# A change to a kernel

A Trainium2 kernel in Tile. Each change is traced through the code before it is run; then its result is given, and at the end why.

## The inputs

From the reference program:

~~~python
D_MODEL = 1024
BATCH = 1
SEQ = 512
DEPTH = 1
CHUNK = 64
HEAD_DIM = 64
N_HEADS_FOX = 8
N_HEADS_CHUNK = 8
WIDTH_FOX = N_HEADS_FOX * HEAD_DIM
WIDTH_CHUNK = N_HEADS_CHUNK * HEAD_DIM
LEFT_CHUNKS = 8
BAND_CHUNKS = LEFT_CHUNKS + 1
REL_CLIP = 128
Q_BLOCK = 128
D_FF = 2816
CONV_WIDTH = 3
LN_EPS = 1e-5
N_MOD = 6
PROJ_SIZES = (WIDTH_FOX, WIDTH_FOX, WIDTH_FOX, N_HEADS_FOX,
              WIDTH_CHUNK, WIDTH_CHUNK, WIDTH_CHUNK, D_MODEL, D_MODEL)
PROJ_COLS = sum(PROJ_SIZES)
DEPTH_2 = 2
N_MIXERS = 2
N_META = 16
N_HEADS = 16
QK_NOPE_DIM = 64
QK_ROPE_DIM = 32
QK_HEAD_DIM = QK_NOPE_DIM + QK_ROPE_DIM
V_HEAD_DIM = 64
Q_LORA_RANK = 384
KV_LORA_RANK = 256
ROPE_THETA = 10000.0
POOL_WINDOWS = (2, 4, 8, 16)
N_POOL_GROUPS = len(POOL_WINDOWS)
POOL_GROUP_DIM = D_MODEL // N_POOL_GROUPS
NORM_EPS = 1e-6
N_MLA_LAYERS = len(range(0, DEPTH_2, N_MIXERS))
N_POOL_LAYERS = DEPTH_2 - N_MLA_LAYERS
_drawn_inputs = setup_inputs
def setup_inputs(seed=0):
    out = dict(first_inputs(seed))
    for name, value in second_inputs(seed + 1).items():
        if name != "x":
            out[name + "_2"] = value
    return out
def setup_inputs(seed=0):
    import zlib
    import numpy as np
    out = dict(_drawn_inputs(seed))
    spreads = {}
    factors = {'rel_bias': 2.98, 'conv_b': 5.038, 'b_ada': 2.886, 'ffn_conv_b_2': 5.217}
    for name, (base, spread) in spreads.items():
        noise = np.random.default_rng([zlib.crc32(name.encode()), seed]).standard_normal(out[name].shape)
        drawn = base * np.exp(spread * noise) if base else spread * noise
        out[name] = __import__('jax').numpy.asarray(drawn.astype(out[name].dtype))
    for name, factor in factors.items():
        out[name] = (out[name] * factor).astype(out[name].dtype)
    return out
~~~

## The kernel

This version passes the check below. Parts that the changes do not touch are left out, as marked.

~~~python
import numpy as np
import concourse.bacc as bacc
import concourse.bass as bass
import concourse.tile as tile
from concourse import mybir
from concourse.bass_utils import run_bass_kernel_spmd
from concourse.masks import make_identity
F32 = mybir.dt.float32
F32R = mybir.dt.float32r
AF = mybir.ActivationFunctionType
ALU = mybir.AluOpType
PSUM = bass.MemoryType.PSUM
P = 128
D = 1024
KT = 8
T1 = 512
META = 16
T2 = META + T1
D_FF = 2816
NG = D_FF // P
PARTS = ((0, 8), (8, 16), (16, 22))
NEG = -1e30
POS = 1e30
TT_ = 106
QT = tuple((i * TT_, min(T2, (i + 1) * TT_)) for i in range(5))
SLOT = 530
C_QA, C_KA, C_VA, C_F, C_QC, C_KC, C_VC, C_GA, C_GC = 0, 512, 1024, 1536, 1544, 2056, 2568, 3080, 4104
def _sm_layout():
    entries = [
        ("b_ada", 48), ("cw1", 132), ("cb1", 44), ("ln1_g", 8), ("ln1_b", 8), ("ln2_g", 8), ("ln2_b", 8),
        ("mpre", 16), ("mpost", 16), ("fpre", 16), ("fpost", 16), ("qn", 3), ("kvn", 2), ("pscale", 8),
        ("cw2", 264), ("cb2", 88), ("b_f", 8), ("sgn", 1),
    ]
    off, o = {}, 0
    for n, w in entries:
        off[n] = o
        o += w
    return off, o
SM_OFF, SM_N = _sm_layout()
def _cols(v):
    v = np.asarray(v).reshape(-1)
    return np.ascontiguousarray(v.reshape(-1, P).T)
def _tiles(w):
    k, m = w.shape
    return np.ascontiguousarray(w.reshape(k // P, P, m // P, P).transpose(2, 1, 0, 3).reshape(m // P, P, k))
def _rhs(w, c):
    k, m = w.shape
    n = (k // P) // c
    return np.ascontiguousarray(w.reshape(n, c, P, m).transpose(0, 2, 1, 3).reshape(n, P, c * m))
def _pair(t, n):
    a, p, c = t.shape
    return np.ascontiguousarray(t.reshape(a // n, n, p, c).transpose(0, 2, 1, 3).reshape(a // n, p, n * c))
def pack(inputs):
# ... lines 54 to 70 left out
    a["wout"] = _tiles(g["w_out"][0])
    def ffn(nm, up, down):
        t = _tiles(up)
        a[nm + "u"] = np.ascontiguousarray(t.reshape(2, NG, P, D).transpose(1, 0, 2, 3).reshape(2 * NG, P, D))
        for i, (lo, hi) in enumerate(PARTS):
            a[f"{nm}d{i}"] = _tiles(down[lo * P:hi * P])
    ffn("f0", g["w_up"][0], g["w_down"][0])
    ffn("f1", g["ffn_w_up_2"][0], g["ffn_w_down_2"][0])
    ffn("f2", g["ffn_w_up_2"][1], g["ffn_w_down_2"][1])
    dq = g["mla_w_dqkv_2"][0]
    x1, x2 = dq[:, 640:656], dq[:, 656:672]
    a["wdq"] = _tiles(np.concatenate([dq[:, :640], x1, x2, x2, x1, x1, x2, x2, x1], 1))
    uq = g["mla_w_uq_2"][0].reshape(384, 16, 96)
    cols = [uq[:, 2 * p:2 * p + 2, :64].reshape(384, P) for p in range(8)]
    rope = [uq[:, 8 * i:8 * i + 8, 64 + 16 * j:80 + 16 * j].reshape(384, P) for i in range(2) for j in range(2)]
    a["wuqr"] = _pair(_tiles(np.concatenate(rope, 1)), 2)
    a["wuqn"] = _pair(_tiles(np.concatenate(cols, 1)), 2)
    ukv = g["mla_w_ukv_2"][0].reshape(256, 16, P)
    a["wukn"] = _pair(_tiles(np.ascontiguousarray(ukv[:, :, :64]).reshape(256, 1024)), 2)
    a["wukv"] = np.concatenate([_rhs(np.ascontiguousarray(ukv[:, 4 * i:4 * i + 4, 64:]).reshape(256, 256), 2) for i in range(4)], 0)
    a["wo"] = _tiles(g["mla_w_o_2"][0])
    a["wpool"] = np.stack([_pair(_tiles(g["pool_w_group_2"][0, i]), 2)[0] for i in range(4)], 0)
    rel = g["rel_bias"][0]
    p_, f_ = np.arange(P)[:, None], np.arange(512)[None, :]
    idx = np.clip(p_ - f_ + 384, -128, 128) + 128
    bt = rel[:, idx]
    bt[:, :64, 448:] = NEG
    a["bt"] = np.ascontiguousarray(bt)
    cw = lambda v: np.concatenate([_cols(v[j]) for j in range(3)], 1)
    both = lambda n: np.concatenate([_cols(g[n][i]) for i in range(2)], 1)
    sgn = np.ones((P, 1), np.float32)
    sgn[32:48] = -1.0
    parts = [
# ... lines 104 to 108 left out
    ]
    a["sm"] = np.ascontiguousarray(np.concatenate(parts, 1))
    assert a["sm"].shape == (P, SM_N)
    s_, c_ = np.arange(P)[:, None], np.arange(552)[None, :]
# ... lines 113 to 116 left out
    a["rope"] = np.ascontiguousarray(
        np.stack([np.tile(np.cos(ang).T, (8, 1)), np.tile(np.sin(ang).T, (8, 1))], 1).astype(np.float32))
    return a
class Kern:
    ATT = ("mm",)
    WIDE = ("mm", "s", "mm", "s", "mm")
    def __init__(self, nc, tc, a, out, stop=None, dbg=None):
        self.nc, self.tc, self.a, self.out = nc, tc, a, out
        self.stop, self.dbg = stop, dbg
    def slot2(self, tag, nm):
        return self.pool.tile([P, 2, SLOT], F32R, tag=tag, name=nm, bufs=self.nbuf[tag])
    def slotf2(self, tag, nm):
        return self.pool.tile([P, 2, SLOT], F32, tag=tag, name=nm, bufs=self.nbuf[tag])
    def slot(self, tag, nm, dt=F32):
        return self.pool.tile([P, SLOT], dt, tag=tag, name=nm, bufs=self.nbuf[tag])
    def small(self, nm, n=1):
        return self.pool.tile([P, n], F32, tag=f"sml{n}", name=nm, bufs={1: 24, 16: 6}.get(n, 2))
    def ps(self, tag="mm", nm="ps"):
        return self.psum.tile([P, 512], F32, tag=tag, name=nm, bufs=self.nbank[tag])
    def smc(self, name, i=0):
        o = SM_OFF[name] + i
        return self.sm[:, o:o + 1]
    def load(self, out, in_):
        return self.nc.sync.dma_start(out=out, in_=in_)
    def weights(self, src, tag=None):
        nc, n = self.nc, src.shape[-1]
        raw = self.pool.tile([P, 1040], F32, tag="raw", name="raw", bufs=self.nbuf["raw"])
        self.load(raw[:, :n], src)
        if tag:
            hi, lo = (self.slot2(tag, nm).rearrange("p a b -> p (a b)") for nm in ("whx", "wlx"))
        else:
            hi = self.pool.tile([P, 1040], F32R, tag="whi", name="whi", bufs=self.nbuf["whi"])
            lo = self.pool.tile([P, 1040], F32R, tag="wlo", name="wlo", bufs=self.nbuf["wlo"])
        nc.scalar.activation(out=hi[:, :n], in_=raw[:, :n], func=AF.Copy)
        nc.vector.tensor_tensor(out=lo[:, :n], in0=raw[:, :n], in1=hi[:, :n].bitcast(F32), op=ALU.subtract)
        return hi, lo
    def mm(self, out, lhsT, rhs, start, stop):
        self.nc.tensor.matmul(out, lhsT=lhsT, rhs=rhs, start=start, stop=stop)
    def mm3(self, outs, w, off, x, cols, start, stop):
        hi, lo = w
        for i, (l, r) in enumerate(((hi, 0), (hi, 1), (lo, 0))):
            for o, (c0, c1) in zip(outs, cols):
                self.mm(o[:, :c1 - c0], l[:, off:off + P], x[:, r, c0:c1], start and i == 0, stop and i == 2)
    def next_tag(self):
        self.cyc = self.cyc[1:] + self.cyc[:1]
        return self.cyc[-1]
    def gemm(self, w, xs, cols, off=0):
        outs = [self.ps(self.next_tag()) for _ in cols]
        for k, x in enumerate(xs):
            self.mm3(outs, w, off + k * P, x, cols, k == 0, k == len(xs) - 1)
        return outs
    def gemm_group(self, ws, xs, cols, offs=None):
        outs = [[self.ps(self.next_tag()) for _ in cols] for _ in ws]
        for k, x in enumerate(xs):
            for i, (w, o) in enumerate(zip(ws, outs)):
                self.mm3(o, w, (offs[i] if offs else 0) + k * P, x, cols, k == 0, k == len(xs) - 1)
        return outs
    def split(self, hl, src, c0, c1, src0=None, ph=slice(None)):
        nc = self.nc
        s = src
        nc.scalar.activation(out=hl[ph, 0, c0:c1], in_=s, func=AF.Copy)
        nc.vector.tensor_tensor(out=hl[ph, 1, c0:c1], in0=s, in1=hl[ph, 0, c0:c1].bitcast(F32), op=ALU.subtract)
    def total(self, tiles, c0, c1):
        out = self.ps("pt")
        for i, t in enumerate(tiles):
            self.mm(out[:, :c1 - c0], self.ones, t[:, c0:c1], i == 0, i == len(tiles) - 1)
        return out
    @staticmethod
    def subs(n):
        k = 1
        while n % k or n // k > P:
            k += 1
        return k, n // k
    def rstd(self, tiles, c0, c1, width, eps):
        nc = self.nc
        n = c1 - c0
        k, r = self.subs(n)
        ps = self.ps("o")
        for j in range(k):
            for i, t in enumerate(tiles):
                self.mm(ps[:r, j:j + 1], t[:, c0 + j * r:c0 + (j + 1) * r], self.ones[:, :1], i == 0, i == len(tiles) - 1)
        v = self.small("rv", 16)
        nc.vector.tensor_scalar(out=v[:r, :k], in0=ps[:r, :k], scalar1=1.0 / width, scalar2=eps, op0=ALU.mult, op1=ALU.add)
        nc.gpsimd.tensor_tensor(out=v[:r, :k], in0=v[:r, :k], in1=self.nhalf[:r].to_broadcast([r, k]), op=ALU.pow)
        dg = self.slot("T", "dg")
        out = self.ps("pt")
        self.spread(v, dg, out, k, r)
        return out
    def build(self):
        nc, tc, a = self.nc, self.tc, self.a
        from contextlib import ExitStack
        with ExitStack() as ctx:
            self.pool = ctx.enter_context(tc.tile_pool(name="main", bufs=1))
            self.psum = ctx.enter_context(tc.tile_pool(name="psum", bufs=1, space=PSUM))
            self.nbuf = {"raw": 3, "whi": 3, "wlo": 3, "H": 8, "A": 10, "O": 8, "V": 6, "P": 7, "T": 7}
            self.nbank = {"mm": 3, "s": 2, "pt": 2, "o": 1}
            self.cyc = self.ATT
            self.consts()
            self.block1()
            if self.stop in ("mix", "x1", "b1"):
                return
            self.block2()
    def consts(self):
        nc, a = self.nc, self.a
        self.sm = self.pool.tile([P, SM_N], F32, tag="sm", name="sm")
        self.mask = self.pool.tile([P, 552], F32, tag="mask", name="mask")
        self.ident = self.pool.tile([P, P], F32, tag="ident", name="ident")
        self.ones = self.pool.tile([P, P], F32, tag="ones", name="ones")
        self.nhalf = self.pool.tile([P, 1], F32, tag="nhalf", name="nhalf")
        nc.gpsimd.memset(self.ones, 1.0)
        nc.gpsimd.memset(self.nhalf, -0.5)
        make_identity(nc, self.ident)
    def mod_col(self, i, plus_one):
        nc = self.nc
        raw = self.pool.tile([P, 1040], F32, tag="raw", name="araw", bufs=self.nbuf["raw"])
        self.load(raw[:, :D], self.a["wada"][i])
        acc = self.mods[:, i:i + 1]
        junk = self.pool.tile([P, 1040], F32, tag="wlo", name="junk", bufs=self.nbuf["wlo"])
        nc.vector.tensor_tensor_reduce(out=junk[:, :D], in0=raw[:, :D], in1=self.cond, op0=ALU.mult, op1=ALU.add,
                                       scale=1.0, scalar=0.0, accum_out=acc)
        nc.vector.tensor_scalar(out=acc, in0=acc, scalar1=self.smc("b_ada", i), scalar2=1.0 if plus_one else 0.0,
                                op0=ALU.add, op1=ALU.add)
    def mod(self, grp, j):
        i = grp * 8 + j
        return self.mods[:, i:i + 1]
    def ln_start(self):
        self.ls = [self.slot("T", f"ls{i}") for i in range(3)]
    def ln_accum(self, x, m, c0, c1):
# ... lines 245 to 247 left out
        cs = slice(c0, c1)
        def sq(q):
            t = s2[:, cs]
            if q:
                t = self.slot("P", "lq")[:, :n]
            nc.scalar.activation(out=t, in_=x[q][:, cs], func=AF.Square)
            if q:
                nc.gpsimd.tensor_tensor(out=s2[:, cs], in0=s2[:, cs], in1=t, op=ALU.add)
# ... lines 256 to 272 left out
    def ln_finish(self, s1, s2, c0, c1, shift=None):
# ... lines 274 to 276 left out
        ps = self.ps("o")
# ... lines 278 to 292 left out
        dg = self.slot("T", "dg")
        out = self.ps("pt")
        self.spread(v, dg, out, 2 * k, r)
        return out
    def spread(self, v, dg, out, k, r):
        nc = self.nc
        nc.vector.tensor_tensor(out=dg[:r, :k * r].rearrange("p (k t) -> p k t", k=k),
                                in0=self.ident[:r, :r].unsqueeze(1).to_broadcast([r, k, r]),
                                in1=v[:r, :k].unsqueeze(2).to_broadcast([r, k, r]), op=ALU.mult)
        self.mm(out[:, :k * r], self.ones[:r, :], dg[:r, :k * r], True, True)
    def sumsq(self, tiles, c0, c1):
        nc = self.nc
        acc = self.slot("T", "sqa")
        for i, t in enumerate(tiles):
            if i == 0:
                nc.scalar.activation(out=acc[:, c0:c1], in_=t[:, c0:c1], func=AF.Square)
                continue
            q = self.slot("P", "sq")
            nc.scalar.activation(out=q[:, c0:c1], in_=t[:, c0:c1], func=AF.Square)
            nc.vector.tensor_tensor(out=acc[:, c0:c1], in0=acc[:, c0:c1], in1=q[:, c0:c1], op=ALU.add)
        return [acc]
    def block1(self):
        nc, a = self.nc, self.a
        cols = ((0, T1),)
        xp = [self.slotf2("O", f"x{i}") for i in range(4)]
        x = [xp[i // 2][:, i % 2, :] for i in range(8)]
        self.mods = self.pool.tile([P, 48], F32, tag="mods", name="mods")
# ... lines 320 to 330 left out
        for c0 in (0, 256):
# ... lines 332 to 335 left out
        mm = [self.ps(), self.ps(), self.ps(), self.ps('pt')]
# ... lines 337 to 356 left out
        st = {"fq0": fq}
        def f_qk(nm, i):
            pair[nm] = self.qkproj(i)
        def f_va1():
            vs["a1"], fl = self.vproj([a["wva1"][0], a["wva1"][1]], 260, "a1", 1)
            st["fq1"] = self.fox_f(fl, 1)
        def f_vc(i):
            vs[f"c{i}"], _ = self.vproj([a["wvc"][2 * i], a["wvc"][2 * i + 1]], 256, f"c{i}", None)
        fill = {0: lambda: f_qk("a2", 0), 1: f_va1, 2: lambda: f_qk("a3", 1), 4: lambda: f_qk("c0", 2), 5: lambda: f_vc(0),
                6: lambda: f_qk("c1", 3), 8: lambda: f_qk("c2", 4), 10: lambda: f_qk("c3", 5), 9: lambda: f_vc(1)}
        def stage_a(i):
            br, h = ("a", i) if i < 8 else ("c", i - 8)
            qk = pair[f"{br}{h // 2}"]
            if br == "a":
                return self.head_scores(qk, h % 2, st[f"fq{h // 4}"], 32 * (h % 4))
            bt = self.slot("T", "bt")
            self.load(bt[:, :512], a["bt"][h])
            nc.gpsimd.tensor_scalar(out=bt[:, :512], in0=bt[:, :512], scalar1=-1.0, scalar2=None, op0=ALU.mult)
            return self.head_scores(qk, h % 2, bt=bt)
        gates = {}
        def gate(m):
            gates[m] = mg = self.slotf2("A", "mg")
            for e in range(2):
                w = self.weights(a["wgate"][2 * m + e])
                g = self.gemm(w, h, cols)[0]
                nc.scalar.activation(out=mg[:, e, :T1], in_=g, func=AF.Copy)
        for m, i in enumerate((11, 12, 13, 14)):
            fill[i] = lambda m=m: gate(m)
        pr = {0: stage_a(0)}
        of = None
# ... lines 387 to 430 left out
        V, C, F = self.lnv, self.lnc, self.lnf
        def sums(t, c0, q0, n, j):
            for blk in range(2):
                o = stats[c0 // 256][:, :12].rearrange("p (q b) -> p b q", b=2)[:, blk, q0:q0 + n]
                self.mm(o, t[:, blk * P:blk * P + P], V[:, j, q0:q0 + n] if n > 1 else self.ones[:, :1], False, q0 == 5 and blk == 1)
# ... lines 436 to 438 left out
            def take(q):
                nc.vector.tensor_tensor(out=x[q][:, cs], in0=x[q][:, cs], in1=pv[:, cs], op=ALU.add)
                for i in range(2):
                    t = self.slot("P", "lq")[:, :n] if q else qacc[:, i, cs]
                    nc.scalar.activation(out=t, in_=x[q][:, cs], func=AF.Square, scale=self.smc("ln1_g", q) if i else 1.0)
                    if q:
                        (nc.vector if q == 7 else nc.gpsimd).tensor_tensor(out=qacc[:, i, cs], in0=qacc[:, i, cs], in1=t, op=ALU.add)
                sums(x[q][:, cs], c0, 0, 4, q)
                if q == 7:
                    for i in range(2):
                        sums(qacc[:, i, cs], c0, 4 + i, 1, 0)
# ... lines 450 to 458 left out
        def fin_mix(m, outs, cs):
            for g, (c0, c1) in zip(outs, cs):
                nc.vector.scalar_tensor_tensor(out=x[m][:, c0:c1], in0=g[:, :c1 - c0], scalar=self.mod(2, m), in1=x[m][:, c0:c1],
                                               op0=ALU.mult, op1=ALU.add)
                for h0 in range(c0, c1, 256):
                    accum(m, h0, h0 + 256)
        def pre_mix(m):
            if m % 2 == 0:
                t = xpair[m // 2][:, :, :T1]
                self.load(t, a["xT"][m * P:(m + 2) * P].rearrange("(a p) t -> p a t", p=P))
                nc.scalar.activation(out=t, in_=t, func=AF.Copy, scale=alpha)
# ... lines 470 to 472 left out
            t = self.ps("pt")
# ... lines 474 to 478 left out
        def norm_mix(c0, c1):
# ... lines 480 to 510 left out
            R = self.small("R", 4)
            tt(out=R[:, :2], in0=r, in1=r2, op=ALU.mult)
            dg = self.slot("T", "dg")
            rp = self.ps("pt")
# ... lines 515 to 518 left out
            tp = self.ps("pt")
# ... lines 520 to 529 left out
                br = self.ps("pt")
# ... lines 531 to 537 left out
            dg, rp = self.slot("T", "dg"), self.ps("pt")
# ... lines 539 to 543 left out
        def fin(m, outs, cs):
            f = self.facc[m]
            for g, (c0, c1) in zip(outs, cs):
                nc.vector.tensor_tensor(out=f[:, c0:c1], in0=g[:, :c1 - c0], in1=f[:, c0:c1], op=ALU.add)
                nc.vector.scalar_tensor_tensor(out=x[m][:, c0:c1], in0=f[:, c0:c1], scalar=self.mod(5, m), in1=x[m][:, c0:c1],
                                               op0=ALU.mult, op1=ALU.add)
                self.ln_accum(x, m, c0, c1)
        def pre_up(g):
            if 2 <= g < 10:
                self.mod_col(38 + g, True)
                t = x[g - 2][:, :T1]
                nc.gpsimd.tensor_tensor(out=t, in0=t, in1=rdt[:, 0, :T1], op=ALU.mult)
                nc.gpsimd.tensor_tensor(out=t, in0=t, in1=rdt[:, 1, :T1], op=ALU.subtract)
                nc.gpsimd.tensor_scalar(out=t, in0=t, scalar1=self.lnab[:, g - 2:g - 1], scalar2=self.lnab[:, 6 + g:7 + g],
                                        op0=ALU.mult, op1=ALU.add)
            if g == 12:
                self.ln_start()
        def pre_fin():
            xn = [self.slotf2("O", f"xd{i}") for i in range(4)]
            self.X = X = [xn[i // 2][:, i % 2, :] for i in range(8)]
            self.hn = [self.slot2("H", f"a{j}") for j in range(8)]
            self.S2, self.R2 = self.slot("T", "S2"), self.slot("T", "R2")
            self.mla_prefetch()
        def norm_out(c0, c1):
            n = c1 - c0
            X = self.X
# ... lines 570 to 581 left out
                self.pre_tile(m, "mpre", 0, b0, b1)
# ... lines 583 to 587 left out
    def ln_features(self):
# ... lines 589 to 591 left out
        tile_ = lambda nm, *sh: self.pool.tile([P, *sh], F32, tag=nm, name=nm)
        self.lnv, self.lnf, self.lnc, self.lnab = tile_("lnv", 8, 6), tile_("lnf", 8, 4), tile_("lnc", 4), tile_("lnab", 16)
        V, F = self.lnv, self.lnf
# ... lines 595 to 598 left out
        ps = self.ps("o")
# ... lines 600 to 613 left out
        ps = self.ps("o")
        self.mm(ps[:, :4], self.ones, k[:, 2:6], True, True)
        nc.vector.tensor_copy(out=self.lnc, in_=ps[:, :4])
        sc, sh = self.mods[:, 32:40], self.mods[:, 24:32]
        tt(out=F[:, :, 0], in0=g, in1=sc, op=ALU.mult)
        tt(out=F[:, :, 1], in0=bc, in1=sc, op=ALU.mult)
        nc.vector.tensor_copy(out=F[:, :, 2], in_=sc)
        nc.vector.tensor_copy(out=F[:, :, 3], in_=sh)
        ts(out=self.lnab[:, :8], in0=g, scalar1=2.0 ** 0.25, scalar2=None, op0=ALU.mult)
        ts(out=self.lnab[:, 8:], in0=b, scalar1=2.0 ** 0.25, scalar2=None, op0=ALU.mult)
    def pre_tile(self, j, gname, gi, c0, c1):
        nc = self.nc
        g = self.smc(gname, gi + j)
        xs, h, n = self.X[j][:, c0:c1], self.hn[j], c1 - c0
        nc.scalar.activation(out=h[:, 0, c0:c1], in_=xs, func=AF.Copy, scale=g)
        nc.vector.scalar_tensor_tensor(out=h[:, 1, c0:c1], in0=xs, scalar=g, in1=h[:, 0, c0:c1].bitcast(F32),
                                       op0=ALU.mult, op1=ALU.subtract)
        q = self.slot("P", "q")[:, :n] if j else self.S2[:, c0:c1]
        nc.scalar.activation(out=q, in_=xs, func=AF.Square)
        if j:
            nc.gpsimd.tensor_tensor(out=self.S2[:, c0:c1], in0=self.S2[:, c0:c1], in1=q, op=ALU.add)
    def pre_scale(self, c0, c1):
        r = self.rstd([self.S2], c0, c1, D, 1e-6)
        self.nc.scalar.activation(out=self.R2[:, c0:c1], in_=r[:, :c1 - c0], func=AF.Copy)
    def post_half(self, sq, gname, gi, c0, c1, nxt=None):
        nc = self.nc
        n = c1 - c0
        F, X = self.facc, self.X
        r = self.rstd([sq], c0, c1, D, 1e-6)
        for j in range(8):
            nc.vector.tensor_tensor(out=F[j][:, c0:c1], in0=F[j][:, c0:c1], in1=r[:, :n], op=ALU.mult)
            nc.vector.scalar_tensor_tensor(out=X[j][:, c0:c1], in0=F[j][:, c0:c1], scalar=self.smc(gname, gi + j),
                                           in1=X[j][:, c0:c1], op0=ALU.mult, op1=ALU.add)
            if nxt:
                self.pre_tile(j, nxt[0], nxt[1], c0, c1)
        if nxt:
            self.pre_scale(c0, c1)
    def produce(self, src, xs, cols, halves, fin, norm, prefetch=None, pre=None):
        for m in range(6):
            if pre:
                pre(m)
            w = self.weights(src[m])
            fin(m, self.gemm(w, xs, cols), cols)
        if pre:
            pre(6)
            pre(7)
        if prefetch:
            prefetch()
        ws = [self.weights(src[m]) for m in (6, 7)]
        for c in halves:
            for m, w in zip((6, 7), ws):
                fin(m, self.gemm(w, xs, (c,)), (c,))
            norm(*c)
    def ffn_prefetch(self, nm):
        u = self.a[nm + "u"]
        self.pre_w = [self.weights(u[i], tag=t) for i, t in enumerate("VVVA")]
    def mla_prefetch(self):
        self.pre_w = [self.weights(self.a["wdq"][i], tag=t) for i, t in enumerate("VVVA")]
    def dump(self, tiles, n):
        for m, t in enumerate(tiles):
            self.load(self.dbg[m * P:(m + 1) * P, :n], t[:, :n])
    def modulate(self, x, r, dr, h, gs, gb, j, c0, c1, early=False):
        nc = self.nc
        t = self.slot("P", "mt")
        t = t[:, :c1 - c0]
        (nc.gpsimd if early else nc.vector).tensor_tensor(out=t, in0=x, in1=r, op=ALU.mult)
        nc.vector.tensor_tensor(out=t, in0=t, in1=dr, op=ALU.subtract)
        nc.scalar.activation(out=t, in_=t, func=AF.Identity, scale=self.mod(gs, j), bias=self.mod(gb, j))
        self.split(h, t, c0, c1)
    def vmm(self, outs, w, off, n, x, start, stop, tiles=None):
        hi, lo = w
        tiles = tiles or tuple((i * P, (i + 1) * P) for i in range(4))
        for o, (t0, t1) in zip(outs, tiles):
            for i, (l, r) in enumerate(((0, hi), (1, hi), (0, lo))):
                self.mm(o[:t1 - t0, :n], x[:, l, t0:t1], r[:, off:off + n], start and i == 0, stop and i == 2)
    def vevac(self, outs, nm, half, rows=P, first=0):
        nc = self.nc
        vs, fl = [], None
# ... lines 692 to 696 left out
                self.vtile = self.slot2("V", f"vs{nm}")
# ... lines 698 to 706 left out
        return vs, fl
    def vproj(self, chunks, n, nm, half):
        outs = [self.ps(t) for t in ('mm', 'mm', 'mm', 'mm')]
        for c, src in enumerate(chunks):
            w = self.weights(src)
            for k in range(4):
                kt = 4 * c + k
                self.vmm(outs, w, k * n, n, self.hb[kt], kt == 0, kt == 7)
        return self.vevac(outs, nm, half)
    def qkproj(self, i):
        outs = []
        for s in range(2):
            w = self.weights(self.a["wqk"][2 * i + s])
            outs.append(self.gemm(w, self.hb, ((0, T1),))[0])
        return self.qkevac(outs[0], outs[1], -0.125)
    def qkevac(self, q, k, scale):
        nc = self.nc
        qs = self.slot2("A", "qs")
        lo, hi = slice(0, 64), slice(64, 128)
# ... lines 726 to 736 left out
    def fox_f(self, z, half):
# ... lines 738 to 746 left out
        ps = self.ps()
# ... lines 748 to 756 left out
        return fqk
    def softmax(self, pt, rows, n, mn, nm):
        nc = self.nc
        s = self.small("ssum")
        nc.scalar.activation(out=pt[:rows, :n], in_=pt[:rows, :n], func=AF.Exp, bias=mn[:rows], scale=-1.0, accum_out=s[:rows])
        rs = self.small("srec")
        nc.vector.reciprocal(out=rs[:rows], in_=s[:rows])
        nc.gpsimd.tensor_scalar(out=pt[:rows, :n], in0=pt[:rows, :n], scalar1=rs[:rows], scalar2=None, op0=ALU.mult)
    def probs(self, scores, bias):
        nc = self.nc
        ps = []
# ... lines 768 to 782 left out
            t = self.ps("pt")
# ... lines 784 to 797 left out
    def fold(self, o, e, dst):
        nc = self.nc
        r = slice(64 * e, 64 * e + 64)
        t = self.slot("T", "fold")
        nc.scalar.activation(out=t[r, :T1], in_=o[64:128, :T1], func=AF.Copy)
        nc.vector.tensor_tensor(out=dst[r, :T1], in0=o[0:64, :T1], in1=t[r, :T1], op=ALU.add)
    def head_scores(self, qk, e, fqk=None, fb=0, bt=None):
        qs, ks = qk
        def scores(i, n):
            sc = self.ps("s")
            m = max(n, 256)
            for r in range(2):
                self.mm(sc[:, :m], qs[:, e, i * P:(i + 1) * P], ks[e][:, r, :m], r == 0, r == 1 and fqk is None)
            if fqk is not None:
                self.mm(sc[:, :m], fqk[fb:fb + 4, 0, i * P:(i + 1) * P], fqk[fb:fb + 4, 1, :m], False, True)
            return sc
# ... lines 814 to 816 left out
    def ffn(self, nm, h, scale, spans0, spans, ocols, halves, cw, cwi, cb, cbi, fin, norm, pre_fin=None, pre=None):
        nc, a = self.nc, self.a
        c0, c1 = spans[0][1], spans[-1][2]
        facc = [self.slotf2("O", f"{nm}acc{i}") for i in range(4)]
        self.facc = [facc[i // 2][:, i % 2, :] for i in range(8)]
        G = {}
        def taps(ch):
            return [self.smc(cw, cwi + j * 2 * NG + ch) for j in range(3)], self.smc(cb, cbi + ch)
        def shifts(t, src, i0, o0, o1, wc):
            for sh in (1, 2):
                z = max(0, sh - (o0 - i0))
                nc.vector.scalar_tensor_tensor(out=t[:, o0 + z:o1], in0=src[:, o0 + z - sh - i0:o1 - sh - i0], scalar=wc[2 - sh],
                                               in1=t[:, o0 + z:o1], op0=ALU.mult, op1=ALU.add)
        def evac(t, o, span, ch):
            i0, o0, o1 = span
            if scale is not None:
                e0 = i0 if i0 == spans[0][0] else o0
                nc.vector.tensor_tensor(out=t[:, e0:o1], in0=o[:, e0 - i0:o1 - i0], in1=scale[:, e0:o1], op=ALU.mult)
                return
            wc, b = taps(ch)
            nc.scalar.activation(out=t[:, o0:o1], in_=o[:, o0 - i0:o1 - i0], func=AF.Identity, scale=wc[2], bias=b)
            shifts(t, o, i0, o0, o1, wc)
        def conv(t, ch):
            if scale is None:
                return t
            wc, b = taps(ch)
            u, t = t, self.slot("T", "ct")
            i0 = spans[0][0]
            nc.scalar.activation(out=t[:, c0:c1], in_=u[:, c0:c1], func=AF.Identity, scale=wc[2], bias=b)
            shifts(t, u[:, i0:], i0, c0, c1, wc)
            return t
        def gate(g, ta, tv):
            ta, tv = conv(ta, g), conv(tv, NG + g)
            nc.scalar.activation(out=ta[:, c0:c1], in_=ta[:, c0:c1], func=AF.Silu)
            nc.vector.tensor_tensor(out=ta[:, c0:c1], in0=ta[:, c0:c1], in1=tv[:, c0:c1], op=ALU.mult)
            G[g] = self.slot2("A", "G")
            self.split(G[g], ta[:, c0:c1], c0, c1)
        def tile_for(s):
            return self.slot("P" if scale is not None or s == 0 else "T", "ut")
        def first():
            ts = [tile_for(i % 2) for i in range(4)]
            for sp in spans0:
                outs = self.gemm_group(self.pre_w, h, ((sp[0], sp[2]),))
                for i, o in enumerate(outs):
                    evac(ts[i], o[0], sp, i % 2 * NG + i // 2)
            for g in range(2):
                gate(g, ts[2 * g], ts[2 * g + 1])
        def up(g):
            ts = []
            if pre is not None:
                pre(g)
            for s in range(2):
                w = self.weights(a[nm + "u"][2 * g + s])
                outs = self.gemm(w, h, tuple((sp[0], sp[2]) for sp in spans))
                t = tile_for(s)
                for o, sp in zip(outs, spans):
                    evac(t, o, sp, s * NG + g)
                ts.append(t)
            gate(g, *ts)
        first()
        done = 2
        for p, (lo, hi) in enumerate(PARTS):
# ... lines 879 to 895 left out
    def rms_apply(self, x, r, out, c0, c1, g):
        nc = self.nc
        n = c1 - c0
        t = self.slot("P", "rt")
        nc.vector.tensor_tensor(out=t[:, :n], in0=x, in1=r[:, :n], op=ALU.mult)
        nc.scalar.activation(out=out[:, 0, c0:c1], in_=t[:, :n], func=AF.Copy, scale=g)
        nc.vector.scalar_tensor_tensor(out=out[:, 1, c0:c1], in0=t[:, :n], scalar=g, in1=out[:, 0, c0:c1].bitcast(F32),
                                       op0=ALU.mult, op1=ALU.subtract)
    def fin_acc(self, m, outs, ocols, sq, add):
        nc = self.nc
        f = self.facc[m]
        for o, (c0, c1) in zip(outs, ocols):
            n = c1 - c0
            if add:
                nc.vector.tensor_tensor(out=f[:, c0:c1], in0=o[:, :n], in1=f[:, c0:c1], op=ALU.add)
            else:
                nc.vector.tensor_copy(out=f[:, c0:c1], in_=o[:, :n])
            if m == 0:
                nc.scalar.activation(out=sq[:, c0:c1], in_=f[:, c0:c1], func=AF.Square)
            else:
                q = self.slot("P", "q")
                nc.scalar.activation(out=q[:, :n], in_=f[:, c0:c1], func=AF.Square)
                (nc.vector if m == 7 else nc.gpsimd).tensor_tensor(out=sq[:, c0:c1], in0=sq[:, c0:c1], in1=q[:, :n], op=ALU.add)
    def fresh(self, nxt):
        self.hn = [self.slot2("H", f"h{j}") for j in range(8)]
        self.S2, self.R2 = self.slot("T", "S2"), self.slot("T", "R2")
    def block2(self):
        nc, a = self.nc, self.a
        cols = ((0, 264), (264, 528))
        sq = self.slot("T", "sqm")
        self.mla(cols, sq)
        if self.stop == "mla":
            return self.dump(self.X, T2)
        sq0 = self.slot("T", "sq0")
        sp = ((0, 0, 264), (264, 264, 528))
        self.ffn("f1", self.hn, self.R2, sp, sp, cols, cols, "cw2", 0, "cb2", 0,
                 lambda m, o, cs: self.fin_acc(m, o, cs, sq0, True),
                 lambda c0, c1: self.post_half(sq0, "fpost", 0, c0, c1, ("mpre", 8)), lambda: self.fresh(None))
        if self.stop == "l0":
            return self.dump(self.X, T2)
        self.pool_mixer(cols)
        if self.stop == "pool":
            return self.dump(self.X, T2)
        sq1 = self.slot("T", "sq1")
        oc = ((16, 272), (272, 528))
        sp = ((14, 16, 272), (272, 272, 528))
        def last(c0, c1):
            self.post_half(sq1, "fpost", 8, c0, c1)
            for m in range(8):
                self.load(self.out[m * P:(m + 1) * P, c0 - META:c1 - META], self.X[m][:, c0:c1])
        self.ffn("f2", self.hn, self.R2, sp, sp, oc, oc, "cw2", 132, "cb2", 44,
                 lambda m, o, cs: self.fin_acc(m, o, cs, sq1, True), last)
    def pool_mixer(self, cols):
        nc, a = self.nc, self.a
        lo = 14
        pc = ((14, 272), (272, 528))
        h, R2 = self.hn, self.R2
        facc = [self.slotf2("O", f"pacc{i}") for i in range(4)]
        F = self.facc = [facc[i // 2][:, i % 2, :] for i in range(8)]
        sq = self.slot("T", "sqp")
        for i, g in enumerate((3, 2, 1, 0)):
            w = self.weights(a["wpool"][g])
            win = 2 ** (g + 1)
            for e in range(2):
                m = 2 * g + e
                outs = self.gemm(w, h[2 * g:2 * g + 2], cols, off=e * 256)
                z = self.slot("P", "z")
                for o, (c0, c1) in zip(outs, cols):
                    nc.vector.tensor_tensor(out=z[:, c0:c1], in0=o[:, :c1 - c0], in1=R2[:, c0:c1], op=ALU.mult)
                s, sh, base = z, 1, 0
                eng = nc.gpsimd if g == 3 and e == 0 else nc.vector
                while sh < win:
                    d = self.slot("T" if sh == 1 else "P", "pw")
                    b = max(base + sh, 0)
                    first = max(lo - (win - 2 * sh), sh)
                    eng.tensor_tensor(out=d[:, first:T2], in0=s[:, first:T2], in1=s[:, first - sh:T2 - sh], op=ALU.add)
                    if win == 16 and first - sh < base:
                        raise ValueError
                    if win == 16:
                        keep = max(lo - (win - 2 * sh), 0)
                        if keep < first:
                            nc.gpsimd.tensor_copy(out=d[:, keep:first], in_=s[:, keep:first])
                    s, sh = d, 2 * sh
                f = F[m]
                nc.vector.scalar_tensor_tensor(out=f[:, lo:T2], in0=s[:, lo:T2], scalar=1.0 / win, in1=z[:, lo:T2],
                                               op0=ALU.mult, op1=ALU.subtract)
                if win == 16:
                    nc.vector.scalar_tensor_tensor(out=f[:, lo:lo + 1], in0=s[:, lo:lo + 1], scalar=1.0 / 15.0, in1=z[:, lo:lo + 1],
                                                   op0=ALU.mult, op1=ALU.subtract)
                nc.scalar.activation(out=f[:, lo:T2], in_=f[:, lo:T2], func=AF.Copy, scale=self.smc("pscale", m))
                q = sq if i + e == 0 else self.slot("P", "q")
                nc.scalar.activation(out=q[:, lo:T2], in_=f[:, lo:T2], func=AF.Square)
                if i + e:
                    nc.gpsimd.tensor_tensor(out=sq[:, lo:T2], in0=sq[:, lo:T2], in1=q[:, lo:T2], op=ALU.add)
        self.fresh(None)
        self.ffn_prefetch("f2")
        for c0, c1 in pc:
            self.post_half(sq, "mpost", 8, c0, c1, ("fpre", 8))
    def mla(self, cols, sq):
        nc, a = self.nc, self.a
        h, R2 = self.hn, self.R2
        scale = -(96.0 ** -0.5)
        c3 = [self.slotf2("A", "craw") for _ in range(3)]
        raw = [c3[i // 2][:, i % 2, :] for i in range(5)]
        def evac(t, o, c0, c1):
            nc.vector.tensor_tensor(out=t[:, c0:c1], in0=o[:, :c1 - c0], in1=R2[:, c0:c1], op=ALU.mult)
        for c0, c1 in ((0, 272), (272, 528)):
            for t, o in zip(raw, self.gemm_group(self.pre_w, h, ((c0, c1),))):
                evac(t, o[0], c0, c1)
        cq = [self.slot2("O", "cqn") for _ in range(3)]
        ckv = [self.slot2("O" if i == 0 else "A", "ckvn") for i in range(2)]
        def norm(src, dst, gn):
            for c0, c1 in cols:
                r = self.rstd(self.sumsq(src, c0, c1), c0, c1, len(src) * P, 1e-6)
                for j, (s, d) in enumerate(zip(src, dst)):
                    self.rms_apply(s[:, c0:c1], r, d, c0, c1, self.smc(gn, j))
        norm(raw[:3], cq, "qn")
        w = self.weights(a["wdq"][4])
        for (c0, c1), o in zip(cols, self.gemm(w, h, cols)):
# ... lines 1015 to 1020 left out
        C, S = rope[:, 0], rope[:, 1]
        krope = self.slot2("A", "krope")
        ku = self.slot("P", "ku")
        for o, (c0, c1) in zip(kr, cols):
# ... lines 1025 to 1032 left out
        O = []
# ... lines 1034 to 1079 left out
        def vquad(i):
            w = self.weights(a["wukv"][i])
            vs = []
            for t in range(5):
                o = self.ps()
                for k in range(2):
                    self.vmm([o], w, k * 256, 256, ckv[k], k == 0, k == 1, tiles=(QT[t],))
                v, _ = self.vevac([o], "m", None, rows=QT[t][1] - QT[t][0], first=t)
                vs.append(v[0])
            return vs
# ... lines 1090 to 1093 left out
        pr = {0: self.mla_probs(*qk[0][0])}
        of = None
# ... lines 1096 to 1111 left out
        facc = [self.slotf2("O", f"macc{i}") for i in range(4)]
        self.facc = [facc[i // 2][:, i % 2, :] for i in range(8)]
        def pre():
            self.hn = [self.slot2("H", f"h{j}") for j in range(8)]
            self.S2, self.R2 = self.slot("T", "S2"), self.slot("T", "R2")
            self.ffn_prefetch("f1")
# ... lines 1118 to 1144 left out
        outs = [(self.ps("o"), 0, 264, 2), (self.ps("mm"), 264, 528, 4)]
# ... lines 1146 to 1154 left out
                t = self.ps("pt")
# ... lines 1156 to 1170 left out
        for o, c0, c1, _ in outs:
# ... lines 1172 to 1175 left out
def kernel(**inputs):
    arrays = pack(inputs)
    nc = bacc.Bacc("TRN2", target_bir_lowering=False, num_devices=1)
    aps = {n: nc.dram_tensor(n, v.shape, mybir.dt.from_np(v.dtype), kind="ExternalInput").ap() for n, v in arrays.items()}
    out = nc.dram_tensor("out_0_dram", (D, T1), F32, kind="ExternalOutput").ap()
    with tile.TileContext(nc) as tc:
        Kern(nc, tc, aps, out).build()
    r = run_bass_kernel_spmd(nc, [arrays], core_ids=[0])
    return np.ascontiguousarray(r.results[0]["out_0_dram"].T)[None]
~~~

## The check

Each version is built for the chip and then run in the instruction-level simulator with its race detector on. The run must end, and the outputs must be finite and agree with the reference within bounds. A version can fail by a data race, a semaphore race, a deadlock, NaN or inf, wrong values, a read of memory that it has not written, or a refusal by the build. The simulator fills memory that was never written with NaN and refuses most reads of bytes that still belong to an earlier tile. Tile gives a tile its slot at its first write; tiles of one tag take their slots in the order in which the code first writes them, while other ready work may be reordered; a deadlock over slots is found when the kernel is built.

## Change 1, to the kernel above

~~~diff
--- before.py
+++ after.py
@@ -24,6 +24,7 @@
 TT_ = 106
 QT = tuple((i * TT_, min(T2, (i + 1) * TT_)) for i in range(5))
 SLOT = 530
+BAND = 440
 C_QA, C_KA, C_VA, C_F, C_QC, C_KC, C_VC, C_GA, C_GC = 0, 512, 1024, 1536, 1544, 2056, 2568, 3080, 4104
 def _sm_layout():
     entries = [
@@ -89,7 +90,14 @@
     a["wukn"] = _pair(_tiles(np.ascontiguousarray(ukv[:, :, :64]).reshape(256, 1024)), 2)
     a["wukv"] = np.concatenate([_rhs(np.ascontiguousarray(ukv[:, 4 * i:4 * i + 4, 64:]).reshape(256, 256), 2) for i in range(4)], 0)
     a["wo"] = _tiles(g["mla_w_o_2"][0])
-    a["wpool"] = np.stack([_pair(_tiles(g["pool_w_group_2"][0, i]), 2)[0] for i in range(4)], 0)
+    wp = g["pool_w_group_2"][0]
+    a["wpool"] = np.concatenate([_pair(_rhs(np.concatenate([wp[i], wp[j]], 1), 2), 1) for i, j in ((3, 2), (1, 0))], 0)
+    d_ = np.arange(BAND)[None, :] - 176 - np.arange(P)[:, None]
+    win = np.stack([((d_ >= 0) & (d_ < w)) / np.float32(w) - (d_ == 0) for w in (16, 8, 4, 2)], 0)
+    a["band"] = np.ascontiguousarray(win.astype(np.float32).reshape(2, 2, P, BAND).transpose(0, 2, 1, 3))
+    edge = np.zeros((P, 4), np.float32)
+    edge[:15, 2] = 1.0 / 15.0 - 1.0 / 16.0
+    a["edge"] = edge
     rel = g["rel_bias"][0]
     p_, f_ = np.arange(P)[:, None], np.arange(512)[None, :]
     idx = np.clip(p_ - f_ + 384, -128, 128) + 128
@@ -138,7 +146,7 @@
         return self.sm[:, o:o + 1]
     def load(self, out, in_):
         return self.nc.sync.dma_start(out=out, in_=in_)
-    def weights(self, src, tag=None):
+    def weights(self, src, tag=None, eng=None):
         nc, n = self.nc, src.shape[-1]
         raw = self.pool.tile([P, 1040], F32, tag="raw", name="raw", bufs=self.nbuf["raw"])
         self.load(raw[:, :n], src)
@@ -148,7 +156,7 @@
             hi = self.pool.tile([P, 1040], F32R, tag="whi", name="whi", bufs=self.nbuf["whi"])
             lo = self.pool.tile([P, 1040], F32R, tag="wlo", name="wlo", bufs=self.nbuf["wlo"])
         nc.scalar.activation(out=hi[:, :n], in_=raw[:, :n], func=AF.Copy)
-        nc.vector.tensor_tensor(out=lo[:, :n], in0=raw[:, :n], in1=hi[:, :n].bitcast(F32), op=ALU.subtract)
+        (eng or nc.vector).tensor_tensor(out=lo[:, :n], in0=raw[:, :n], in1=hi[:, :n].bitcast(F32), op=ALU.subtract)
         return hi, lo
     def mm(self, out, lhsT, rhs, start, stop):
         self.nc.tensor.matmul(out, lhsT=lhsT, rhs=rhs, start=start, stop=stop)
@@ -189,6 +197,13 @@
         return k, n // k
     def rstd(self, tiles, c0, c1, width, eps):
         nc = self.nc
+        v, k, r = self.rstd_columns(tiles, c0, c1, width, eps)
+        dg = self.slot("T", "dg")
+        out = self.ps("pt")
+        self.spread(v, dg, out, k, r)
+        return out
+    def rstd_columns(self, tiles, c0, c1, width, eps):
+        nc = self.nc
         n = c1 - c0
         k, r = self.subs(n)
         ps = self.ps("o")
@@ -198,10 +213,7 @@
         v = self.small("rv", 16)
         nc.vector.tensor_scalar(out=v[:r, :k], in0=ps[:r, :k], scalar1=1.0 / width, scalar2=eps, op0=ALU.mult, op1=ALU.add)
         nc.gpsimd.tensor_tensor(out=v[:r, :k], in0=v[:r, :k], in1=self.nhalf[:r].to_broadcast([r, k]), op=ALU.pow)
-        dg = self.slot("T", "dg")
-        out = self.ps("pt")
-        self.spread(v, dg, out, k, r)
-        return out
+        return v, k, r
     def build(self):
         nc, tc, a = self.nc, self.tc, self.a
         from contextlib import ExitStack
@@ -635,7 +647,7 @@
     def pre_scale(self, c0, c1):
         r = self.rstd([self.S2], c0, c1, D, 1e-6)
         self.nc.scalar.activation(out=self.R2[:, c0:c1], in_=r[:, :c1 - c0], func=AF.Copy)
-    def post_half(self, sq, gname, gi, c0, c1, nxt=None):
+    def post_half(self, sq, gname, gi, c0, c1, nxt=None, columns=False):
         nc = self.nc
         n = c1 - c0
         F, X = self.facc, self.X
@@ -646,7 +658,9 @@
                                            in1=X[j][:, c0:c1], op0=ALU.mult, op1=ALU.add)
             if nxt:
                 self.pre_tile(j, nxt[0], nxt[1], c0, c1)
-        if nxt:
+        if columns:
+            self.rc[c0] = self.rstd_columns([self.S2], c0, c1, D, 1e-6)[0]
+        elif nxt:
             self.pre_scale(c0, c1)
     def produce(self, src, xs, cols, halves, fin, norm, prefetch=None, pre=None):
         for m in range(6):
@@ -664,9 +678,9 @@
             for m, w in zip((6, 7), ws):
                 fin(m, self.gemm(w, xs, (c,)), (c,))
             norm(*c)
-    def ffn_prefetch(self, nm):
+    def ffn_prefetch(self, nm, tags="VVVA", eng=None):
         u = self.a[nm + "u"]
-        self.pre_w = [self.weights(u[i], tag=t) for i, t in enumerate("VVVA")]
+        self.pre_w = [self.weights(u[i], tag=t, eng=eng) for i, t in enumerate(tags)]
     def mla_prefetch(self):
         self.pre_w = [self.weights(self.a["wdq"][i], tag=t) for i, t in enumerate("VVVA")]
     def dump(self, tiles, n):
@@ -930,7 +944,7 @@
         sp = ((0, 0, 264), (264, 264, 528))
         self.ffn("f1", self.hn, self.R2, sp, sp, cols, cols, "cw2", 0, "cb2", 0,
                  lambda m, o, cs: self.fin_acc(m, o, cs, sq0, True),
-                 lambda c0, c1: self.post_half(sq0, "fpost", 0, c0, c1, ("mpre", 8)), lambda: self.fresh(None))
+                 lambda c0, c1: self.post_half(sq0, "fpost", 0, c0, c1, ("mpre", 8), True), self.pool_prefetch)
         if self.stop == "l0":
             return self.dump(self.X, T2)
         self.pool_mixer(cols)
@@ -945,52 +959,83 @@
                 self.load(self.out[m * P:(m + 1) * P, c0 - META:c1 - META], self.X[m][:, c0:c1])
         self.ffn("f2", self.hn, self.R2, sp, sp, oc, oc, "cw2", 132, "cb2", 44,
                  lambda m, o, cs: self.fin_acc(m, o, cs, sq1, True), last)
+    def pool_prefetch(self):
+        nc, a = self.nc, self.a
+        self.fresh(None)
+        self.rc = {}
+        self.band = []
+        for i in range(2):
+            raw = self.pool.tile([P, 1040], F32, tag="raw", name="braw", bufs=self.nbuf["raw"])
+            raw = raw[:, :2 * BAND].rearrange("p (a b) -> p a b", a=2)
+            self.load(raw, a["band"][i])
+            t = self.slot2("V", "band")
+            nc.scalar.activation(out=t[:, :, :BAND], in_=raw, func=AF.Copy)
+            self.band += [t[:, 0], t[:, 1]]
+        self.edge = self.pool.tile([P, 2, 4], F32R, tag="edge", name="edge")
+        er = self.small("er", 4)
+        self.load(er, a["edge"])
+        self.split(self.edge, er, 0, 4)
+        self.wp = [self.weights(a["wpool"][i], eng=nc.gpsimd) for i in range(2)]
+        self.ffn_prefetch("f2", "VVAA", nc.gpsimd)
     def pool_mixer(self, cols):
         nc, a = self.nc, self.a
-        lo = 14
-        pc = ((14, 272), (272, 528))
-        h, R2 = self.hn, self.R2
-        facc = [self.slotf2("O", f"pacc{i}") for i in range(4)]
-        F = self.facc = [facc[i // 2][:, i % 2, :] for i in range(8)]
+        h, F = self.hn, self.facc
         sq = self.slot("T", "sqp")
-        for i, g in enumerate((3, 2, 1, 0)):
-            w = self.weights(a["wpool"][g])
-            win = 2 ** (g + 1)
-            for e in range(2):
-                m = 2 * g + e
-                outs = self.gemm(w, h[2 * g:2 * g + 2], cols, off=e * 256)
-                z = self.slot("P", "z")
-                for o, (c0, c1) in zip(outs, cols):
-                    nc.vector.tensor_tensor(out=z[:, c0:c1], in0=o[:, :c1 - c0], in1=R2[:, c0:c1], op=ALU.mult)
-                s, sh, base = z, 1, 0
-                eng = nc.gpsimd if g == 3 and e == 0 else nc.vector
-                while sh < win:
-                    d = self.slot("T" if sh == 1 else "P", "pw")
-                    b = max(base + sh, 0)
-                    first = max(lo - (win - 2 * sh), sh)
-                    eng.tensor_tensor(out=d[:, first:T2], in0=s[:, first:T2], in1=s[:, first - sh:T2 - sh], op=ALU.add)
-                    if win == 16 and first - sh < base:
-                        raise ValueError
-                    if win == 16:
-                        keep = max(lo - (win - 2 * sh), 0)
-                        if keep < first:
-                            nc.gpsimd.tensor_copy(out=d[:, keep:first], in_=s[:, keep:first])
-                    s, sh = d, 2 * sh
+        S2, R2 = self.slot("T", "S2"), self.slot("T", "R2")
+        r = 88
+        z = {}
+        def products(pr, c0):
+            hi, lo = self.wp[pr]
+            for i in range(c0 // r, c0 // r + 3):
+                t0, t1 = i * r, (i + 1) * r
+                o = self.ps(self.next_tag())
+                for e in range(2):
+                    g = 3 - 2 * pr - e
+                    for k in range(2):
+                        for j, (l, w) in enumerate(((0, hi), (1, hi), (0, lo))):
+                            self.mm(o[:r, 256 * e:256 * e + 256], h[2 * g + k][:, l, t0:t1],
+                                    w[:, k * 512 + 256 * e:k * 512 + 256 * e + 256], k == 0 and j == 0, k == 1 and j == 2)
+                t = z[pr, i] = self.slot2("A", "z")
+                s = self.rc[c0][:r, i % 3:i % 3 + 1]
+                nc.scalar.activation(out=t[:r, 0, :512], in_=o[:r, :], func=AF.Copy, scale=s)
+                nc.vector.scalar_tensor_tensor(out=t[:r, 1, :512], in0=o[:r, :], scalar=s, in1=t[:r, 0, :512].bitcast(F32),
+                                               op0=ALU.mult, op1=ALU.subtract)
+        def means(pr, c0, c1, first):
+            n0 = max(c0, 8)
+            for e in range(4):
+                g = 3 - 2 * pr - e // 2
+                m = 2 * g + e % 2
+                B = self.band[3 - g]
+                o = self.ps(self.next_tag())
+                n = c1 - n0
+                todo = []
+                for i in range(max(0, c0 // r - 1), c0 // r + 3):
+                    w = n if i >= c0 // r else 16
+                    off = n0 - i * r + 176
+                    for l in range(2):
+                        todo.append((o[:, :w], z[pr, i][:r, l, e * P:(e + 1) * P], B[:r, off:off + w]))
+                todo = todo[-2:] + todo[:-2]
+                if g == 3 and c0 == 0:
+                    for l, b in ((0, 0), (1, 0), (0, 1)):
+                        todo.append((o[:, 4:8], z[pr, 0][:r, l, e * P:(e + 1) * P], self.edge[:r, b]))
+                for j, (out, lhsT, rhs) in enumerate(todo):
+                    self.mm(out, lhsT, rhs, j == 0, j == len(todo) - 1)
                 f = F[m]
-                nc.vector.scalar_tensor_tensor(out=f[:, lo:T2], in0=s[:, lo:T2], scalar=1.0 / win, in1=z[:, lo:T2],
-                                               op0=ALU.mult, op1=ALU.subtract)
-                if win == 16:
-                    nc.vector.scalar_tensor_tensor(out=f[:, lo:lo + 1], in0=s[:, lo:lo + 1], scalar=1.0 / 15.0, in1=z[:, lo:lo + 1],
-                                                   op0=ALU.mult, op1=ALU.subtract)
-                nc.scalar.activation(out=f[:, lo:T2], in_=f[:, lo:T2], func=AF.Copy, scale=self.smc("pscale", m))
-                q = sq if i + e == 0 else self.slot("P", "q")
-                nc.scalar.activation(out=q[:, lo:T2], in_=f[:, lo:T2], func=AF.Square)
-                if i + e:
-                    nc.gpsimd.tensor_tensor(out=sq[:, lo:T2], in0=sq[:, lo:T2], in1=q[:, lo:T2], op=ALU.add)
-        self.fresh(None)
-        self.ffn_prefetch("f2")
-        for c0, c1 in pc:
-            self.post_half(sq, "mpost", 8, c0, c1, ("fpre", 8))
+                b0 = max(c0, 14)
+                src = o[:, b0 - n0:n]
+                nc.scalar.activation(out=f[:, b0:c1], in_=src, func=AF.Copy, scale=self.smc("pscale", m))
+                q = sq[:, b0:c1] if first and e == 0 else self.slot("P", "q")[:, b0:c1]
+                nc.scalar.activation(out=q, in_=f[:, b0:c1], func=AF.Square)
+                if not (first and e == 0):
+                    nc.gpsimd.tensor_tensor(out=sq[:, b0:c1], in0=sq[:, b0:c1], in1=q, op=ALU.add)
+        for c0, c1 in cols:
+            for pr in range(2):
+                products(pr, c0)
+            for pr in range(2):
+                means(pr, c0, c1, pr == 0)
+            if c0 == 0:
+                self.S2, self.R2 = S2, R2
+            self.post_half(sq, "mpost", 8, max(c0, 14), c1, ("fpre", 8))
     def mla(self, cols, sq):
         nc, a = self.nc, self.a
         h, R2 = self.hn, self.R2
~~~

### Trace

1. The diff in order.
 - Constant `BAND = 440`.
 - `pack`: `wpool` becomes 2 x [128, 1024], and new arrays `band` (2, 128, 2, 440) and `edge` (128, 4) appear.
 - `weights` gains `eng` for the low-part subtraction (tags raw, whi, wlo, or a named tag).
 - `rstd` is cut in two; `rstd_columns` returns the `sml16` tile, k and r, using bank "o".
 - `post_half` gains `columns`, storing into `self.rc`.
 - `ffn_prefetch` gains tags and engine.
 - The f1 call passes `self.pool_prefetch` as `pre_fin`.
 - `pool_prefetch` is new: fresh H and T tiles, two V band tiles, a new tag "edge", `sml4`, two untagged `weights` (whi, wlo), and f2's first weights in V, V, A, A.
 - `pool_mixer` is rewritten as matmuls: z in A, PSUM through `next_tag`, results in the old `facc`.

2. Packing. `np.concatenate([wp[i], wp[j]], 1)` is 256 x 512. `_rhs(…, 2)` gives (1, 128, 1024), and `_pair(…, 1)` keeps it. Element k, column c sits at `k * 512 + c`, which is what `w[:, k * 512 + 256 * e:…]` reads. Block e holds group 3 - 2·pr - e, matching `g`. The layout is right.

3. Is the band indexed in bounds and at the right lag? Output column c is token n0 + c. The band column is n0 + c - 88i + 176, so d = token - (88i + p).
 - First half: n0 = 8, n = 256. Offsets are 184, 96, 8, and the greatest end is 440.
 - Second half: n0 = 264, n = 264. i = 2 has offset 264 and width 16; i = 3 runs from 176 to 440; i = 5 runs from 0 to 264.
 All fit in 440, and a 16-wide window reaches back 15 tokens, which the 16 columns of i = 2 cover. Band values such as 1/16 - 1 are short binary fractions, so one copy of them suffices.

4. Token 14 needs 1/15. Edge column 2 lands in `o[:, 4:8]` at column 6, token 8 + 6 = 14, over rows 0..14. `split` writes both planes of `self.edge` before they are read, and the three products are hi·hi, lo·hi and hi·lo. This matches the removed special case.

5. Accumulation flags in `means`. `todo[-2:] + todo[:-2]` puts the last tile, at full width n, first with start. Every later matmul, including width 16 and the edge, adds onto columns already written. In `products` the e = 1 start clears bits over the whole bank after the e = 0 group has finished. The Trainium skill's PSUM page says `first_mm` clears bits and not data, so columns 0..255 survive.

6. Scale columns. `subs(264)` gives k = 3, r = 88. `rc[0]` and `rc[264]` are keyed by the halves in `cols`, and `i % 3` picks 0, 1, 2 for both. `self.rc = {}` is set in `pool_prefetch`. The `sml16` tag has 6 slots; two are held. ScalarE and VectorE each read one PSUM input and write SBUF, which is legal. GpSimd's subtraction in `weights` touches only SBUF.

7. In-place `hn`. `pool_mixer` does not renew H, so `post_half` overwrites h at 14..264 after the first half. Second-half `products` read tokens 264..527 only, so no needed value is lost. f2 reads from column 14.

8. Tag A, 10 slots. f2's prefetch takes 4 (two weights, hi and lo). The last part of f1 holds G[16..21], 6 tiles, so all 10 are in use, then 6 are free for z. First half: 6 z tiles fit. Second half: z[0,2] and z[1,2] remain live and 6 more are written, 8 against 6. z[0,3..5] and z[1,3] fit. z[1,4] waits for z[0,2..5] to be released by `means(0, 264, …)`, which reads no z[1,·]. Two PSUM tiles can sit waiting while another of the 3 "mm" banks serves the means. This is tight, but no cycle follows from it alone. Tag V: 2 bands + 4 = 6 of 6, once f1's first weights are consumed.

9. Tags whi and wlo, 3 slots each. Does anything keep more than 3 alive? `self.wp = [self.weights(a["wpool"][i], eng=nc.gpsimd) for i in range(2)]` has no tag, so it takes 2 of the 3 slots. Their last read is `products(pr, 264)` in `pool_mixer`. Their first reads need `h` = the fresh `hn`, written by `pre_tile` inside f1's `post_half`.

10. What is written after them? `produce` does `if prefetch: prefetch()` and then `ws = [self.weights(src[m]) for m in (6, 7)]`, also untagged, and both are used in each half before `norm(*c)`. By hand: weights 3, 4, 5 fill the slots; wp[0] takes 3's slot, wp[1] takes 4's, ws[0] takes 5's. ws[1] needs a fourth. ws[0] is not released until the second half's m = 6 product. wp is not released until `pool_mixer`.

11. Is there an escape? The first half's m = 7 product needs ws[1]. `norm(0, 264)` needs `fin(7, …)`. `norm` writes `hn` and `rc[0]`, which `products` need. The second half's m = 6 product could run early, since it depends only on ws[0], G and facc, and releases ws[0]; does that open the cycle?

12. Correcting step 10: ws[0]'s release need not wait on `norm`. Second-half `fin(6)` uses a PSUM bank, `facc[6]` at 264..528, and `sq[:, 264:528]`; none is written by the first-half norm. PSUM order is the obstacle: through `next_tag`, the m = 7 first-half output precedes the second-half m = 6 output in code order. The cycle of tags decides whether the same tag sits between them. With `ATT`, all outputs are "mm", so m = 7's first half must be written first, and that needs ws[1]. With `WIDE` the pattern mm, s, mm, s, mm may put the two on different tags. The next outputs of either tag, and the P-tag `q` tiles in `fin_acc`, also come in code order: `q = self.slot("P", "q")` for m = 7's first half precedes m = 6's second-half `q`. The adding of `q` is not needed to release ws[0], but the matmuls are.

13. The escape therefore needs the scheduler to hoist a later half past a blocked one, on a favourable tag phase. The first half also contains `norm`'s "o" and "pt" banks, which are other tags.

14. The call of `produce` from `ffn` lies in left-out lines. `fin(m, outs, cols)`, `norm(c0, c1)`, `halves` and `pre_fin` match its signature, but the call is not visible. A different tail that keeps one weight at a time would leave room.

15. Remaining places: "edge" adds about 32 bytes. The fresh `R2` of f1 is never written, so it takes no slot. T holds sqp, S2, R2 and short-lived tiles within 7.

16. Weighing: arithmetic, indices and flags hold. The strongest fault is four long-lived weights in three whi/wlo slots, closing a cycle through `norm` and `pool_mixer`; it would be met at build. The forecast is a slot deadlock, with doubt from the unseen tail of `ffn` and the possible hoist.

Verdict before the run: it deadlocks (chance of passing: 36 in 100).

### Result

The version deadlocked.

~~~text
DeadlockException: Deadlock detected!
Tile whi_16034 (needed by I-16036, InstActivation from kernel.py::158) is waiting for a slot of tag 'whi' (without tag= or offset=, a tile's tag is its name) of pool 'main' (bufs=3); all of that tag's slots are held by whi_15992, whi_15998, whi_16028.
Tile raw_17189 (needed by I-17190, InstDMACopy from kernel.py::148) is waiting for a slot of tag 'raw' (without tag= or offset=, a tile's tag is its name) of pool 'main' (bufs=3); all of that tag's slots are held by raw_16032, raw_17058, raw_17117.
If the tiles on a line above must be live at the same time, raise bufs= for their tag or give some of them another tag.
  line 1226, in kernel: with tile.TileContext(nc) as tc:
~~~

## Trying a fix

Steps 9 and 10 found it: whi_15992 and whi_15998 are the two `self.wp` weights, whi_16028 is `ws[0]`, and whi_16034 is `ws[1]`, which finds no fourth slot. raw_16032 is the raw tile of `ws[1]`, held behind it; `wp` must follow `ws`.

~~~diff
--- before.py
+++ after.py
@@ -976,9 +976,9 @@
         self.load(er, a["edge"])
         self.split(self.edge, er, 0, 4)
-        self.wp = [self.weights(a["wpool"][i], eng=nc.gpsimd) for i in range(2)]
         self.ffn_prefetch("f2", "VVAA", nc.gpsimd)
     def pool_mixer(self, cols):
         nc, a = self.nc, self.a
         h, F = self.hn, self.facc
+        self.wp = [self.weights(a["wpool"][i], eng=nc.gpsimd) for i in range(2)]
         sq = self.slot("T", "sqp")
         S2, R2 = self.slot("T", "S2"), self.slot("T", "R2")
~~~

With `ws` written first, wp[0] can take the third slot of whi and wlo, and wp[1] waits only for `ws[0]`, whose second-half product needs no `wp`. No space is added. Later f2 weights wait for `products`, which do not need them. The remaining risk is tag A, where z[1,4] waits for the second-half means while PSUM banks are held, and an arithmetic fault that the build had hidden. A pass is more likely than not. Chance of passing: 73 in 100.

The patched version passed the check.

The run confirms that loading `wp` after f1's last weights cures the deadlock; the patched version was not run on a chip. That whi_16028 and whi_16034 are `ws` rests on the left-out call in `ffn`, which the try took as certain. "`wp` must follow `ws`" is too strong: the message also names more bufs or another tag. Given up is the prefetch of `wp` ahead of f1's last two weights; the band and f2 prefetches stay.

## Why change 1 failed

The deciding rule comes from the check's text and the message: tiles of one tag share its slots and are first written in code order, so prefetched tiles whose release waits for work that needs later tiles of their tag must leave that work enough slots. Before the change, each `wpool` weight was loaded inside `pool_mixer`, after f1's last weights in code order, so these got their slots first. The changed `eng` plays no part in the cycle.

On a chip. The build stops while the instructions are being ordered, so no program exists and nothing reaches a chip.

The trace in hindsight. Steps 9 and 10 decided it, and they hold for the slots and the wait through `norm` and `pool_mixer`. Step 10 took the tail of f1 from `produce`, while the call from `ffn` is left out, as step 14 admits; the message fits that reading. The failing run answers steps 11 to 13: no hoist of the second half's m = 6 product freed a slot. It also speaks against step 14's tail that keeps one weight at a time. The tight `A` count of step 8 remains in the patched version and closed no cycle there.

To carry over. When a weight prefetch is moved ahead of the end of a phase, count the slots that it leaves of its tag against the later tiles of that tag that the phase must hold at once. Check too whether the prefetched tile's reader depends on that phase's result.
